# A change to a kernel

A Trainium2 kernel in raw Bass. Each change is traced through the code before it is run; then its result is given, and at the end why.

## The inputs

From the reference program:

~~~python
D_MODEL = 1024
BATCH = 1
SEQ = 2048
DEPTH = 2
CHUNK = 64
N_A_LAYERS = DEPTH // 2
N_B_LAYERS = DEPTH - N_A_LAYERS
RET_HEADS = 4
RET_QK_DIM = D_MODEL // RET_HEADS
RET_V_DIM = 2 * RET_QK_DIM
RET_WIDTH = RET_HEADS * RET_V_DIM
SWA_HEADS = 16
SWA_KV_HEADS = 2
SWA_GROUP = SWA_HEADS // SWA_KV_HEADS
SWA_HEAD_DIM = 64
SWA_WIDTH = SWA_HEADS * SWA_HEAD_DIM
WINDOW = 128
WINDOW_CHUNKS = WINDOW // CHUNK
ROPE_THETA = 10000.0
EPS = 1e-6
NEG_INF = -1e30
kernel_name = "yoco_retention_swa_sink_hybrid"
_drawn_inputs = setup_inputs
def setup_inputs(seed: int = 0) -> dict:
    key = jax.random.key(seed)
    ks = jax.random.split(key, 12)
    f32 = jnp.float32
    x = jax.random.normal(ks[0], (BATCH, SEQ, D_MODEL), f32)
    ret_norm = 1.0 + 0.02 * jax.random.normal(ks[1], (N_A_LAYERS, D_MODEL), f32)
    ret_w_in = jax.random.normal(ks[2], (N_A_LAYERS, D_MODEL, 2 * D_MODEL + 2 * RET_WIDTH), f32) * D_MODEL ** -0.5
    ret_w_out = jax.random.normal(ks[3], (N_A_LAYERS, RET_WIDTH, D_MODEL), f32) * RET_WIDTH ** -0.5
    kv_norm = 1.0 + 0.02 * jax.random.normal(ks[4], (D_MODEL,), f32)
    w_kv = jax.random.normal(ks[5], (D_MODEL, 2 * SWA_KV_HEADS * SWA_HEAD_DIM), f32) * D_MODEL ** -0.5
    swa_norm = 1.0 + 0.02 * jax.random.normal(ks[6], (N_B_LAYERS, D_MODEL), f32)
    swa_w_in = jax.random.normal(ks[7], (N_B_LAYERS, D_MODEL, 2 * SWA_WIDTH), f32) * D_MODEL ** -0.5
    swa_sinks = 2.0 + jax.random.normal(ks[8], (N_B_LAYERS, SWA_HEADS), f32)
    swa_w_out = jax.random.normal(ks[9], (N_B_LAYERS, SWA_WIDTH, D_MODEL), f32) * SWA_WIDTH ** -0.5
    final_norm = 1.0 + 0.02 * jax.random.normal(ks[10], (D_MODEL,), f32)
    return {"x": x, "ret_norm": ret_norm, "ret_w_in": ret_w_in, "ret_w_out": ret_w_out,
            "kv_norm": kv_norm, "w_kv": w_kv, "swa_norm": swa_norm, "swa_w_in": swa_w_in,
            "swa_sinks": swa_sinks, "swa_w_out": swa_w_out, "final_norm": final_norm}
def setup_inputs(seed=0):
    import zlib
    import numpy as np
    out = dict(_drawn_inputs(seed))
    spreads = {}
    factors = {'kv_norm': 8.0, 'swa_norm': 8.0, 'swa_sinks': 8.0, 'final_norm': 2.923}
    for name, (base, spread) in spreads.items():
        noise = np.random.default_rng([zlib.crc32(name.encode()), seed]).standard_normal(out[name].shape)
        drawn = base * np.exp(spread * noise) if base else spread * noise
        out[name] = __import__('jax').numpy.asarray(drawn.astype(out[name].dtype))
    for name, factor in factors.items():
        out[name] = (out[name] * factor).astype(out[name].dtype)
    return out
~~~

## The kernel

This version passes the check below. Parts that the changes do not touch are left out, as marked.

~~~python
from contextlib import ExitStack
import numpy as np
import concourse.bass as bass
from concourse import mybir
F32 = mybir.dt.float32
F32R = mybir.dt.float32r
I32 = mybir.dt.int32
ALU = mybir.AluOpType
ACT = mybir.ActivationFunctionType
AX_X = mybir.AxisListType.X
P = 128
SEQ, D = 2048, 1024
BT = 512
BLOCKS = SEQ // BT
TT = BT // P
KT = D // P
HEADS, DK, DV = 4, 256, 512
RC = 256
SH, SKV, SD = 16, 2, 64
# ... lines 20 to 26 stand in the diff
POST_CHUNKS = 14
KV, Q0, Q1, O0 = 0, 1, 5, 10
GATE_CHUNK = [3, 3, 4, 4, 7, 7, 8, 9]
HALF_CHUNKS = (8, 9)
# ... lines 31 to 33 left out
    def __init__(self, sem, head=0, post=0, unit=1, credit=0):
        self.sem, self.head, self.post = sem, head, post
        self.unit, self.credit = unit, credit
        self.total = HEADS * head + post
class Place:
    def __init__(self, section, b=0, h=None):
        self.section, self.b, self.h = section, b, h
    def __call__(self, c, n):
        if self.section == "start":
            return n * c.unit
        base = c.credit + n
        if self.section == "post":
            base += HEADS * c.head
        assert base > 0
        value = self.b * (c.total * c.unit) + base * c.unit
        if self.section == "head" and c.head:
            value = value + self.h * (c.head * c.unit)
        return value
def build(nc, x, x_t, stream, rope_a, rope_b, mask, ident, ret_cols, gains, sinks, fnorm, out):
    with ExitStack() as ctx:
        def sb(name, shape, dt=F32):
            return ctx.enter_context(nc.sbuf_tensor(name, shape, dt))
        def count(name, **kw):
            return Count(ctx.enter_context(nc.semaphore(name)), **kw)
        ps = ctx.enter_context(nc.psum_tensor("ps", [P, 8, 512], F32))
# ... lines 59 to 63 left out
        hres = sb("hres", [P, TT, D])
        xhi = sb("xhi", [P, KT, BT], F32R)
        xlo = sb("xlo", [P, KT, BT], F32R)
        state = sb("state", [P, HEADS * 2 * DV])
        kwin = sb("kwin", [P, SKV, 10, CH])
        vwin = sb("vwin", [P, 2, 2, TT, P], F32R)
        idt = sb("idt", [P, P])
        ones = sb("ones", [P, P])
        cosa = sb("cosa", [P, 2, BT])
        cosb = sb("cosb", [P, 2, TT * 32])
        tri = sb("tri", [P, 2 * RC])
        rcol = sb("rcol", [P, HEADS * 16])
# ... lines 76 to 89 stand in the diff
        ov2 = sb("ov2", [P, 4])
        ors = sb("ors", [P, 4])
# ... lines 92 to 107 left out
        vhl = [fr[:, 6144 + i * 2048:6144 + (i + 1) * 2048].rearrange("p (t e) -> p t e", t=TT) for i in range(2)]
# ... lines 109 to 112 left out
        ff = sb("ff", [P, 10240])
# ... lines 114 to 116 left out
        sg = ff[:, 2048:4096].rearrange("p (t e) -> p t e", t=TT)
# ... lines 118 to 122 left out
        rrow = cosa[:, 0, :]
        rdiag = ff[:, 8704:9216].rearrange("p (t k) -> p t k", t=TT)
        qrot = ff[:, 9216:9728]
        qsin = ff[:, 9728:10240]
# ... lines 127 to 138 stand in the diff
        w_stored = [count(f"w_stored{i}", head=4, post=7, unit=16) for i in range(2)]
        w_used = count("w_used", head=8, post=14, credit=2)
        ropes_loaded = count("ropes_loaded", post=2, unit=16, credit=2)
        x_loaded = count("x_loaded", post=1, unit=16, credit=1)
# ... lines 143 to 161 stand in the diff
        rrow_mm = count("inverse_rms_row", post=1)
# ... lines 163 to 170 left out
        v_hi = count("v_hi", head=4)
        v_lo = count("v_lo", head=4)
# ... lines 173 to 189 left out
        o_rstd = count("o_rstd", head=1)
# ... lines 191 to 194 left out
        g_silu = count("g_silu", head=4)
# ... lines 196 to 214 left out
        q2_tr = count("q_transposed", post=8)
        q2_out = count("q_stored", post=8)
        g2_mm = count("gate_tile", post=3)
        g2_scaled = count("gate_scaled", post=8)
        g2_silu = count("gate_silu", post=8)
        qk = count("qk", post=16)
# ... lines 221 to 238 left out
        h2_add = count("h_added_window", post=8, credit=5)
# ... lines 240 to 246 stand in the diff
            return [w[c % 2].rearrange("p (k n) -> p k n", k=kt) for w in (whi, wlo)]
        def chunk_gain(n):
            c = n - HEADS * HEAD_CHUNKS
            if c < 0 or c >= O0:
                return None
            if c == KV:
                return 1, 0, KT, CHUNK
            if c in (Q0, Q0 + 1, Q1, Q1 + 1):
                return 2, 4 * ((c - Q0) % 2), 4, CHUNK
# ... lines 256 to 264 stand in the diff
                post = n - HEADS * HEAD_CHUNKS
                row = n - (post > HALF_CHUNKS[0])
                first = CHUNK // 2 if post == HALF_CHUNKS[1] else 0
                return stream[row * P:(row + 1) * P, first:first + width(n)]
            def store_chunk(n):
# ... lines 270 to 280 stand in the diff
            for i in range(2):
                sp.wait_ge(w_stored[i].sem, 16 * (BLOCK_CHUNKS // 2))
            def load_split(at, c, src, width):
                sp.wait_ge(w_used.sem, at(w_used, c - 1))
                sp.dma_start(whl[c % 2][:, :, 0:width].bitcast(F32), src).then_inc(w_ready[c % 2].sem, 16)
            with sp.Fori(1, BLOCKS) as b:
# ... lines 287 to 291 left out
                for c in range(POST_CHUNKS):
                    n = HEADS * HEAD_CHUNKS + c
                    load_split(at, c, split_w[n * P:(n + 1) * P, :, 0:width(n)], width(n))
        @block.gpsimd
        def _(pool):
# ... lines 297 to 313 stand in the diff
                if n >= 2:
                    pool.wait_ge(w_stored[n % 2].sem, 16 * (n // 2))
                if chunk_gain(n) is None:
                    ins = pool.tensor_scalar(whi[n % 2], raw[n % 2][:, :], 1.0, 1.0, ALU.mult, ALU.mult)
                else:
                    norm, first_kt, kts, width = chunk_gain(n)
                    hi, src = [v[:, 0:width].rearrange("p (k n) -> p k n", k=kts) for v in (whi[n % 2], raw[n % 2])]
                    for k in range(kts):
# ... lines 322 to 344 stand in the diff
                pe.matmul(dst, lhs[0], rhs[0], start=start, stop=False)
                pe.matmul(dst, lhs[0], rhs[1], start=False, stop=False)
                return pe.matmul(dst, lhs[1], rhs[0], start=False, stop=stop)
            def over_tokens(t, bank, c, width, xs, first_kt, kts, start, stop):
                w = chunk_view(c, kts)
                for k in range(kts):
                    tok = slice(t * P, (t + 1) * P)
                    mm = three(ps[:, bank, 0:width], [v[:, first_kt + k, tok] for v in xs],
                               [v[:, k, 0:width] for v in w], start and k == 0, stop and k == kts - 1)
                return mm
# ... lines 355 to 390 stand in the diff
                            pe.wait_ge(rope_mul.sem, at(rope_mul, t + 2))
                        mm = over_tokens(t, t, 2, DV, xs, 0, 4, True, False)
                    mm.then_inc(w_used.sem, 1)
                    pe.wait_ge(rope_rot.sem, at(rope_rot, 4))
                    pe.wait_ge(h_add.sem, at(h_add, 0))
                    pe.wait_ge(h2_add.sem, at(h2_add, 0))
# ... lines 397 to 469 left out
                    for n in range(2):
                        w_wait(at, 7 + n - 1)
                        w = chunk_view(6 + n, 4)
                        for t in range(TT):
                            pe.wait_ge(yt_lo.sem, at(yt_lo, t + 1))
                            for e in range(4):
                                mm = three(ps[:, 4 * n + t, :], [v[:, e, t * P:(t + 1) * P] for v in ythl],
                                           [v[:, e, :] for v in w], e == 0, e == 3)
# ... lines 478 to 483 stand in the diff
                    if k == 4:
# ... lines 485 to 632 left out
                for n in range(2):
# ... lines 634 to 653 stand in the diff
                act.dma_start(xt[:, 4 * i:4 * i + 4, :],
                              x_t[bass.ds(blk * P, P), i * 4 * BT:(i + 1) * 4 * BT].rearrange("p (k t) -> p k t", k=4)
                              ).then_inc(xt_loaded[i].sem, 16)
            def load_ropes(blk):
                act.dma_start(cosa[:, :, :], rope_a[bass.ds(blk * P, P), :].rearrange("p (a t) -> p a t", a=2)).then_inc(ropes_loaded.sem, 16)
# ... lines 659 to 689 stand in the diff
                    act.wait_ge(rope_rot.sem, at(rope_rot, 2))
                    act.activation(qhl[0], rot, ACT.Copy).then_inc(q_hi.sem, 1)
                    act.wait_ge(rope_rot.sem, at(rope_rot, 4))
                    act.activation(khl[0], krot, ACT.Copy).then_inc(k_hi.sem, 1)
                    act.wait_ge(a_new.sem, at(a_new, 0))
                    act.sem_inc(passed, 1)
                    act.activation(rhl[0].rearrange("p d e -> p (d e)"), st, ACT.Copy, scale=col(12)).then_inc(r_hi.sem, 1)
                    act.wait_ge(kt_mm.sem, at(kt_mm, 1))
                    act.activation(kthl[0].rearrange("p t d -> p (t d)"), ps[:, 6:8, :].rearrange("p a c -> p (a c)"),
                                   ACT.Copy).then_inc(kt_hi.sem, 1)
                    act.wait_ge(s_mm.sem, at(s_mm, 2))
# ... lines 701 to 717 stand in the diff
                                       ACT.Copy).then_inc(yt_hi.sem, 1)
# ... lines 719 to 722 left out
                    for t in range(TT):
                        if t < 3:
# ... lines 725 to 731 stand in the diff
                if first:
# ... lines 733 to 746 stand in the diff
                for t in range(TT):
                    act.activation(vwin[:, 0, 1, t, :], ps[:, t, P:2 * P], ACT.Copy, scale=rstd[:, t:t + 1]).then_inc(v2_hi.sem, 1)
# ... lines 749 to 772 left out
                for s in range(18):
# ... lines 774 to 784 left out
                    if s >= 1 and s < 17:
# ... lines 786 to 788 left out
                        act.activation(pthl[0][:, (s - 1) % 2, :], ps[:, 6, :], ACT.Copy).then_inc(pt_hi.sem, 1)
# ... lines 790 to 792 left out
                    if s in (10, 11):
                        if s == 10:
                            act.wait_ge(y2.sem, at(y2, 16))
# ... lines 796 to 872 stand in the diff
                if chunk_gain(n) is None:
                    ins = dve.tensor_tensor(wlo[n % 2], raw[n % 2][:, :], whi[n % 2].bitcast(F32), ALU.subtract)
                else:
                    norm, first_kt, kts, width = chunk_gain(n)
                    lo, hi, src = [v[:, 0:width].rearrange("p (k n) -> p k n", k=kts) for v in (wlo[n % 2], whi[n % 2], raw[n % 2])]
                    for k in range(kts):
# ... lines 879 to 901 stand in the diff
                    r_flat = [r.rearrange("p d e -> p (d e)") for r in rhl]
                    def rope(n, dst):
                        both = [P, 2, BT]
                        dve.tensor_tensor(rot, ps[:, 2 * n:2 * n + 2, :], cosa[:, 0:1, :].broadcast_to(both), ALU.mult).then_inc(rope_mul.sem, 1)
                        dve.tensor_tensor(sinp, ps[:, 2 * n:2 * n + 2, :], cosa[:, 1:2, :].broadcast_to(both), ALU.mult).then_inc(rope_mul.sem, 1)
# ... lines 907 to 913 stand in the diff
                    dve.wait_ge(q_hi.sem, at(q_hi, 1))
                    less_hi(qhl[1], rot, qhl[0], q_lo)
                    if first:
# ... lines 917 to 924 left out
# ... lines 925 to 930 stand in the diff
                    for c in range(2):
                        dve.wait_ge(s_mm.sem, at(s_mm, c + 1))
                        dve.tensor_tensor(smask[:, c, :], ps[:, 4 + c, :], tri[:, :], ALU.mult).then_inc(s_masked.sem, 1)
# ... lines 934 to 938 left out
                    if first:
# ... lines 940 to 946 stand in the diff
                        dve.scalar_tensor_tensor(st, st, col(12), ps[:, 2 * c:2 * c + 2, :].rearrange("p d e -> p (d e)"),
                                                 ALU.mult, ALU.add).then_inc(a_new.sem, times)
# ... lines 949 to 982 left out
                    def add_to_h(n, t):
# ... lines 984 to 987 left out
                        cols = hres[:, t, n * 512:(n + 1) * 512]
# ... lines 989 to 994 stand in the diff
# ... lines 995 to 1010 left out
                if first:
# ... lines 1012 to 1018 stand in the diff
                dve.tensor_copy(vwin[SD:P, :, 0, 0, :], vwin[SD:P, :, 1, 3, :].bitcast(F32)).then_inc(v_carry.sem, 1)
                for k in range(KT):
                    dve.wait_ge(x_hi.sem, at(x_hi, k + 1))
# ... lines 1022 to 1028 stand in the diff
                spread(rstd, rdiag_done)
# ... lines 1030 to 1158 left out
                for f in range(4, 8):
                    dve.tensor_tensor(sgt[:, f, :], held[:, f - 4, :], sgt[:, f, :], ALU.mult).then_inc(y2_gated.sem, 1)
                for f in range(4, 8):
                    split_y(f)
# ... lines 1163 to 1169 stand in the diff
                    else:
# ... lines 1171 to 1197 stand in the diff
            one_block(BLOCKS - 1, False, True)
# ... lines 1199 to 1209 left out
    mask = (k * P + j <= i).astype(np.float32).reshape(P, 2 * RC)
    cols = np.zeros((P, HEADS, 16))
# ... lines 1212 to 1228 left out
        for base in (2 * D, 2 * D + HEADS * DV):
# ... lines 1230 to 1242 left out
    gains = np.stack([v.reshape(KT, P).T for v in (inputs["ret_norm"][0], inputs["kv_norm"], inputs["swa_norm"][0])], axis=1)
    s = inputs["swa_sinks"][0].reshape(SKV, 2, 2, 2).transpose(3, 1, 2, 0).reshape(2, 1, 8)
    sinks = np.broadcast_to(s, (2, CH, 8)).reshape(P, 2, 4)
# ... lines 1246 to 1262 left out
~~~

## The check

Each version is built for the chip and then run in the instruction-level simulator with its race detector on. The run must end, and the outputs must be finite and agree with the reference within bounds. A version can fail by a data race, a semaphore race, a deadlock, NaN or inf, wrong values, a read of memory that it has not written, or a refusal by the build. The simulator fills memory that was never written with NaN and refuses most reads of bytes that still belong to an earlier tile.

## Change 1, to the kernel above

~~~diff
--- before.py
+++ after.py
@@ -20,7 +20,7 @@
 CH = 64
 NCH = BT // CH
 EPS = 1e-6
-RSQRT_STEPS = 15
+X_ORDER = (4, 5, 6, 7, 0, 1, 2, 3)
 NEG = -1e30
 CHUNK = 2048
 HEAD_CHUNKS = 8
@@ -76,14 +76,15 @@
         gain = sb("gain", [P, 3, KT])
         sink = sb("sink", [P, 2, 4])
         nprev = sb("nprev", [P, 1])
-        mhalf = sb("mhalf", [P, 4])
+        mhalf = sb("mhalf", [P, 16])
         ssq = sb("ssq", [P, 4])
         rstd = sb("rstd", [P, 4])
         ms = sb("ms", [P, 4])
-        nwa = sb("nwa", [P, 4])
-        xms = sb("xms", [P, 4])
+        xssq = sb("xssq", [P, 16])
+        xms = sb("xms", [P, 16])
+        xall = sb("xall", [P, 16])
         xrstd = sb("xrstd", [P, 4])
-        nwb = sb("nwb", [P, 4])
+        vcol = sb("vcol", [P, HEADS, 4])
         bst = sb("bst", [P, TT, 6])
         mv = sb("mv", [P, TT, 2])
         ov = sb("ov", [P, 4])
@@ -127,12 +128,12 @@
         fn = ff[:, 9216:10240]
         xt = ff[:, 0:4096].rearrange("p (k t) -> p k t", k=KT)
         held = ff[:, 0:2048].rearrange("p (f t) -> p f t", f=4)
-        sqacc = ff[:, 8192:8704]
-        xrow = sqacc
-        sqtmp = ff[:, 9216:10240].rearrange("p (a t) -> p a t", a=2)
-        squares = ff[:, 0:4096].rearrange("p (t d) -> p t d", t=TT)
+        squares = ff[:, 4096:8192].rearrange("p (t d) -> p t d", t=TT)
+        xtok = ff[:, 6144:10240].rearrange("p (t d) -> p t d", t=TT)
         consts = count("consts_loaded")
         inits = count("memory_initialised")
+        mhalf_set = count("exponent_set")
+        gain_loaded = count("gains_loaded")
         w_loaded = [count(f"w_loaded{i}", head=4, post=7, unit=16) for i in range(2)]
         w_hi = count("w_hi", head=8, post=14)
         w_ready = [count(f"w_ready{i}", head=4, post=7, unit=16) for i in range(2)]
@@ -143,19 +144,20 @@
         out_stored = count("out_stored", post=4, unit=16, credit=1)
         fn_loaded = count("fn_loaded", post=1, unit=16)
         xt_loaded = [count(f"xt_loaded{i}", post=1, unit=16, credit=1) for i in range(2)]
-        sq_done = count("x_squares", post=8, credit=8)
-        sq_added = count("x_squares_added", post=7, credit=7)
-        ss_mm = count("x_square_sums", post=1, credit=1)
-        xms_done = count("x_mean_squares", post=1, credit=1)
-        xrstd_done = count("x_inverse_rms", post=1, credit=1)
+        xsq_sum = count("x_square_sums", post=1)
+        xtok_loaded = count("x_rows_loaded", post=1, unit=16)
+        xms_done = count("x_mean_squares", post=1)
+        xrstd_done = count("x_inverse_rms", post=1)
         xdiag_done = count("x_inverse_rms_spread", post=1, credit=1)
         xrow_mm = count("x_inverse_rms_row", post=1, credit=1)
-        xrow_done = count("x_inverse_rms_row_stored", post=1, credit=1)
-        xn_done = count("x_normed", post=8, credit=8)
+        ropes_scaled = count("ropes_scaled", post=1, credit=1)
+        vcol_step = count("x_inverse_rms_chosen", post=1, credit=1)
+        vcol_done = count("v_scales", post=1, credit=1)
         x_hi = count("x_hi", post=16, credit=8)
         x_lo = count("x_lo", post=16, credit=8)
         sq_sum = count("sq_sum", post=8)
-        rsqrt_step = count("rsqrt_step", post=2 * RSQRT_STEPS)
+        ms_done = count("mean_squares", post=2)
+        rstd_done = count("inverse_rms", post=2)
         ht_done = count("h_transposed", post=8)
         cosb_scaled = count("cosb_scaled", post=1)
         rdiag_done = count("inverse_rms_spread", post=1)
@@ -240,7 +242,7 @@
         fin = count("final_normed", post=4)
         nprev_set = count("nprev_set", post=1, credit=1)
         credited = [w_used, out_stored, a_new, o_mm, h_add, h2_add, nprev_set]
-        INITS, CONSTS = 7, 5
+        INITS, CONSTS = 6, 4
         passed = ctx.enter_context(nc.semaphore("waits_passed"))
         block = ctx.enter_context(nc.Block())
         def chunk_view(c, kt):
@@ -256,9 +258,7 @@
             return 2, 0, KT, CHUNK // 2 if c in HALF_CHUNKS else CHUNK
         @block.sync
         def _(sp):
-            for dst, src in ((idt[:, :], ident), (tri[:, :], mask), (rcol[:, :], ret_cols),
-                             (gain[:, :, :], gains), (sink[:, :, :], sinks)):
-                sp.dma_start(dst, src).then_inc(consts.sem, 16)
+            sp.dma_start(gain[:, :, :], gains).then_inc(gain_loaded.sem, 16)
             def width(n):
                 return CHUNK // 2 if n - HEADS * HEAD_CHUNKS in HALF_CHUNKS else CHUNK
             def raw_source(n):
@@ -270,11 +270,13 @@
                 sp.wait_ge(w_ready[n % 2].sem, 16 * (n // 2 + 1))
                 sp.dma_start(split_w[n * P:(n + 1) * P, :, 0:width(n)],
                              whl[n % 2][:, :, 0:width(n)].bitcast(F32)).then_inc(w_stored[n % 2].sem, 16)
-            sp.wait_ge(inits.sem, 1)
             for n in range(BLOCK_CHUNKS):
                 if n >= 2:
                     sp.wait_ge(w_ready[n % 2].sem, 16 * (n // 2))
                 sp.dma_start(raw[n % 2][:, 0:width(n)], raw_source(n)).then_inc(w_loaded[n % 2].sem, 16)
+                if n == 0:
+                    for dst, src in ((idt[:, :], ident), (rcol[:, :], ret_cols), (tri[:, :], mask), (sink[:, :, :], sinks)):
+                        sp.dma_start(dst, src).then_inc(consts.sem, 16)
                 if n >= 1:
                     store_chunk(n - 1)
             store_chunk(BLOCK_CHUNKS - 1)
@@ -297,17 +299,18 @@
             for n, c in enumerate(credited):
                 pool.memset(junk[:, n:n + 1], 0.0).then_inc(c.sem, c.credit * c.unit)
             pool.memset(junk[:, len(credited):len(credited) + 1], 0.0).then_inc(inits.sem, 1)
-            pool.memset(mhalf[:, :], -0.5).then_inc(inits.sem, 1)
+            pool.memset(mhalf[:, :], -0.5).then_inc(mhalf_set.sem, 1)
             pool.memset(ones[:, :], 1.0).then_inc(inits.sem, 1)
             pool.memset(nprev[:, :], NEG).then_inc(inits.sem, 1)
-            pool.memset(state[:, :], 0.0).then_inc(inits.sem, 1)
-            pool.memset(kwin[:, :, :, :], 0.0).then_inc(inits.sem, 1)
-            pool.memset(vwin[:, :, :, :, :].bitcast(F32), 0.0).then_inc(inits.sem, 1)
-            pool.wait_ge(inits.sem, INITS)
-            pool.wait_ge(consts.sem, 16 * CONSTS)
-            def x_root(at):
-                pool.wait_ge(xms_done.sem, at(xms_done, 1))
-                pool.tensor_tensor(xrstd[:, :], xms[:, :], mhalf[:, :], ALU.pow).then_inc(xrstd_done.sem, 1)
+            pool.wait_ge(mhalf_set.sem, 1)
+            pool.wait_ge(gain_loaded.sem, 16)
+            def x_root(n):
+                cols = slice(4, 16) if n else slice(0, 4)
+                pool.wait_ge(xms_done.sem, n + 1)
+                pool.tensor_tensor(xall[:, cols], xms[:, cols], mhalf[:, cols], ALU.pow).then_inc(xrstd_done.sem, 1)
+            def h_root(at, n):
+                pool.wait_ge(ms_done.sem, at(ms_done, n))
+                pool.tensor_tensor(rstd[:, :], ms[:, :], mhalf[:, 0:4], ALU.pow).then_inc(rstd_done.sem, 1)
             def round_chunk(n):
                 pool.wait_ge(w_loaded[n % 2].sem, 16 * (n // 2 + 1))
                 pool.wait_ge(w_used.sem, n + 1)
@@ -322,23 +325,37 @@
                         ins = pool.tensor_scalar(hi[:, k, :], src[:, k, :], gain[:, norm, first_kt + k:first_kt + k + 1], 1.0, ALU.mult, ALU.mult)
                 ins.then_inc(w_hi.sem, 1)
             round_chunk(0)
-            x_root(Place("start"))
+            pool.memset(vwin[:, :, :, :, :].bitcast(F32), 0.0).then_inc(inits.sem, 1)
             def o_root(at):
                 pool.wait_ge(o_var.sem, at(o_var, 1))
-                pool.tensor_tensor(ors[:, :], ov2[:, :], mhalf[:, :], ALU.pow).then_inc(o_rstd.sem, 1)
+                pool.tensor_tensor(ors[:, :], ov2[:, :], mhalf[:, 0:4], ALU.pow).then_inc(o_rstd.sem, 1)
             for h in range(HEADS):
                 for c in range(HEAD_CHUNKS):
                     if h > 0 or c > 0:
                         round_chunk(h * HEAD_CHUNKS + c)
+                    if h == 0 and c == 1:
+                        x_root(0)
+                    if h == 3 and c == 6:
+                        x_root(1)
                     if c == 5:
                         o_root(Place("head", 0, h))
             for c in range(POST_CHUNKS):
                 round_chunk(HEADS * HEAD_CHUNKS + c)
-            x_root(Place("post", 0))
-            with pool.Fori(1, BLOCKS) as b:
+                if c == Q0:
+                    h_root(Place("post", 0), 1)
+            h_root(Place("post", 0), 2)
+            with pool.Fori(1, BLOCKS - 1) as b:
                 with pool.Fori(0, HEADS) as h:
                     o_root(Place("head", b, h))
-                x_root(Place("post", b))
+                h_root(Place("post", b), 1)
+                h_root(Place("post", b), 2)
+            with pool.Fori(0, HEADS) as h:
+                o_root(Place("head", BLOCKS - 1, h))
+            at = Place("post", BLOCKS - 1)
+            h_root(at, 1)
+            for t in range(TT):
+                pool.wait_ge(ms_done.sem, at(ms_done, 2 + t))
+                pool.tensor_tensor(rstd[:, t:t + 1], ms[:, t:t + 1], mhalf[:, 0:1], ALU.pow).then_inc(rstd_done.sem, 1)
         @block.tensor
         def _(pe):
             def three(dst, lhs, rhs, start, stop):
@@ -355,36 +372,32 @@
             xs = [xhi, xlo]
             def w_wait(at, c):
                 pe.wait_ge(w_ready[c % 2].sem, at(w_ready[c % 2], c // 2 + 1))
-            def next_square_sums(at):
-                pe.wait_ge(sq_added.sem, at(sq_added, 7))
-                for t in range(TT):
-                    mm = pe.matmul(ps[:, 0, t:t + 1], sqacc[:, t * P:(t + 1) * P], ones[:, 0:1], start=True, stop=True)
-                mm.then_inc(ss_mm.sem, 1)
-            def next_rms_row(at):
+            def next_rms_row(at, bank):
                 pe.wait_ge(xdiag_done.sem, at(xdiag_done, 1))
                 for t in range(TT):
-                    mm = pe.matmul(ps[:, 0, t * P:(t + 1) * P], rdiag[:, t, :], idt[:, :], start=True, stop=True)
+                    mm = pe.matmul(ps[:, bank, t * P:(t + 1) * P], rdiag[:, t, :], idt[:, :], start=True, stop=True)
                 mm.then_inc(xrow_mm.sem, 1)
-            pe.wait_ge(consts.sem, 16 * CONSTS)
-            pe.wait_ge(inits.sem, INITS)
-            next_square_sums(Place("start"))
-            next_rms_row(Place("start"))
             def one_block(b, first, last):
-                with pe.Fori(0, HEADS) as h:
+                def one_head(h, begin=False):
                     at = Place("head", b, h)
                     pe.wait_ge(h_add.sem, at(h_add, -4))
                     pe.wait_ge(h2_add.sem, at(h2_add, -4))
-                    pe.wait_ge(xrow_done.sem, at(xrow_done, 0))
+                    if not begin:
+                        pe.wait_ge(ropes_scaled.sem, at(ropes_scaled, 0))
                     for c in (0, 1):
                         w_wait(at, c)
                         w = chunk_view(c, KT)
-                        for k in range(KT):
+                        for n, k in enumerate(X_ORDER):
                             if c == 0:
-                                pe.wait_ge(x_lo.sem, at(x_lo, k + 1 - KT))
+                                pe.wait_ge(x_lo.sem, at(x_lo, n + 1 - KT))
                             for f in range(2):
                                 mm = three(ps[:, 2 * c + f, :], [v[:, k, f * P:(f + 1) * P] for v in w],
-                                           [v[:, k, :] for v in xs], k == 0, k == KT - 1)
+                                           [v[:, k, :] for v in xs], n == 0, n == KT - 1)
                         mm.then_inc(w_used.sem, 1)
+                        if begin and c == 0:
+                            pe.wait_ge(consts.sem, 16 * CONSTS)
+                            pe.wait_ge(inits.sem, INITS)
+                            next_rms_row(Place("start"), 4)
                     w_wait(at, 3 - 1)
                     for t in range(TT):
                         if t % 2 == 0:
@@ -478,6 +491,10 @@
                             mm.then_inc(out_mm.sem if t < 3 else w_used.sem, 1)
                             if n == 0 and t == 0:
                                 transpose_y(3)
+                if first:
+                    one_head(0, True)
+                with pe.Fori(1 if first else 0, HEADS) as h:
+                    one_head(h)
                 at = Place("post", b)
                 pe.wait_ge(h_add.sem, at(h_add, -4))
                 for k in range(KT):
@@ -634,20 +651,18 @@
                     w_wait(at, O0 + 3 + n - 1)
                     for t in range(TT):
                         window_out(n, 1, t)
-                        if n == 0 and t == 1:
+                        if n == 0 and t == 3 and not last:
                             pe.wait_ge(h2_add.sem, at(h2_add, 1))
-                            next_square_sums(at)
-                        if n == 0 and t == 3:
-                            next_rms_row(at)
+                            next_rms_row(at, 0)
             one_block(0, True, False)
             with pe.Fori(1, BLOCKS - 1) as b:
                 one_block(b, False, False)
             one_block(BLOCKS - 1, False, True)
         @block.scalar
         def _(act):
-            def square_sums(at, first):
-                for t in range(TT):
-                    if first == 4:
+            def square_sums(at, final):
+                for t in range(TT):
+                    if final:
                         act.wait_ge(h2_add.sem, at(h2_add, 5 + t))
                     act.activation(squares[:, t, :], hres[:, t, :], ACT.Square, accum_out=ssq[:, t:t + 1]).then_inc(sq_sum.sem, 1)
             def load_xt(i, blk):
@@ -659,31 +674,38 @@
                 act.dma_start(cosb[:, :, :], rope_b[bass.ds(blk * P, P), :].rearrange("p (a t) -> p a t", a=2)).then_inc(ropes_loaded.sem, 16)
             def load_x(blk):
                 act.dma_start(hres[:, :, :], x[bass.ds(blk * BT, BT), :].rearrange("(t p) d -> p t d", p=P)).then_inc(x_loaded.sem, 16)
-            def next_squares(at):
-                for n in range(KT):
-                    k = (n + 4) % KT
-                    if k % 4 == 0:
-                        act.wait_ge(xt_loaded[k // 4].sem, at(xt_loaded[k // 4], 1))
-                    if n >= 3:
-                        act.wait_ge(sq_added.sem, at(sq_added, n - 2))
-                    dst = sqacc if n == 0 else sqtmp[:, n % 2, :]
-                    act.activation(dst, xt[:, k, :], ACT.Square).then_inc(sq_done.sem, 1)
-            def next_hi(at):
-                for k in range(KT):
-                    act.wait_ge(xn_done.sem, at(xn_done, k + 1))
+            def next_hi(at, half):
+                act.wait_ge(xt_loaded[half].sem, at(xt_loaded[half], 1))
+                for k in range(4 * half, 4 * half + 4):
                     act.activation(xhi[:, k, :], xt[:, k, :], ACT.Copy, scale=gain[:, 0, k:k + 1]).then_inc(x_hi.sem, 1)
+            def load_rows(blk):
+                act.dma_start(xtok, x[blk * BT:(blk + 1) * BT, :].rearrange("(t p) d -> p t d", p=P)).then_inc(xtok_loaded.sem, 16)
+            def row_squares(blk):
+                act.wait_ge(xtok_loaded.sem, 16 * blk)
+                for t in range(TT):
+                    ins = act.activation(xtok[:, t, :], xtok[:, t, :], ACT.Square, accum_out=xssq[:, 4 * blk + t:4 * blk + t + 1])
+                ins.then_inc(xsq_sum.sem, 1)
             load_xt(1, 0)
             load_xt(0, 0)
-            next_squares(Place("start"))
+            load_x(0)
             load_ropes(0)
-            load_x(0)
+            load_rows(1)
+            act.wait_ge(gain_loaded.sem, 16)
+            next_hi(Place("start"), 1)
+            next_hi(Place("start"), 0)
+            act.wait_ge(x_loaded.sem, 16 * 2)
+            for t in range(TT):
+                ins = act.activation(ps[:, 6:8, :].rearrange("p a c -> p (a c)"), hres[:, t, :], ACT.Square, accum_out=xssq[:, t:t + 1])
+            ins.then_inc(xsq_sum.sem, 1)
             act.wait_ge(consts.sem, 16 * CONSTS)
             act.wait_ge(inits.sem, INITS)
-            next_hi(Place("start"))
+            def store_out(blk):
+                for t in range(TT):
+                    act.wait_ge(fin.sem, Place("post", blk)(fin, t + 1))
+                    act.dma_start(out[bass.ds(blk * BT + t * P, P), :], hres[:, t, :]).then_inc(out_stored.sem, 16)
             def one_block(b, first, last):
-                def one_head(h):
+                def one_head(h, seam=False):
                     at = Place("head", b, h)
-                    n0 = h * HEAD_CHUNKS if first else None
                     col = lambda n: rcol[:, bass.ds(h * 16 + n, 1)]
                     st = state[:, bass.ds(h * (2 * DV), 2 * DV)]
                     act.wait_ge(o_mm.sem, at(o_mm, 0))
@@ -701,17 +723,28 @@
                     for c in range(2):
                         act.wait_ge(s_masked.sem, at(s_masked, c + 1))
                         act.activation(shl[0][:, c].rearrange("p k q -> p (k q)"), smask[:, c, :], ACT.Copy).then_inc(s_hi.sem, 1)
+                    if seam:
+                        store_out(b - 1)
+                    act.wait_ge(vcol_done.sem, at(vcol_done, 0))
                     for t in range(TT):
                         if t < 3:
                             act.wait_ge(v_mm.sem, at(v_mm, t + 1))
                         else:
                             act.wait_ge(w_used.sem, at(w_used, 4))
                         act.sem_inc(passed, 1)
-                        act.activation(vhl[0][:, t, :], ps[:, t, :], ACT.Copy, scale=col(t)).then_inc(v_hi.sem, 1)
+                        act.activation(vhl[0][:, t, :], ps[:, t, :], ACT.Copy, scale=vcol[:, h, t:t + 1]).then_inc(v_hi.sem, 1)
                     act.wait_ge(a_new.sem, at(a_new, 1))
                     act.wait_ge(o_cross.sem, at(o_cross, 1))
                     act.sem_inc(passed, 1)
                     act.activation(rhl[0].rearrange("p d e -> p (d e)"), st, ACT.Copy, scale=col(12)).then_inc(r_hi.sem, 1)
+                    if seam:
+                        act.wait_ge(out_stored.sem, Place("post", b - 1)(out_stored, 4))
+                        load_x(b)
+                    if first and h < BLOCKS - 1:
+                        row_squares(h + 1)
+                        if h + 2 < BLOCKS:
+                            act.wait_ge(xsq_sum.sem, h + 2)
+                            load_rows(h + 2)
                     def yt_to_hi(t):
                         act.wait_ge(yt_mm.sem, at(yt_mm, t + 1))
                         act.activation(ythl[0][:, :, t * P:(t + 1) * P], ps[:, 4 + t, :].rearrange("p (e c) -> p e c", e=4),
@@ -725,7 +758,7 @@
                             act.wait_ge(g_mm.sem, at(g_mm, t + 1))
                         else:
                             act.wait_ge(w_used.sem, at(w_used, 6))
-                        act.activation(sg[:, t, :], ps[:, t, :], ACT.Silu).then_inc(g_silu.sem, 1)
+                        act.activation(sg[:, t, :], ps[:, t, :], ACT.Silu, scale=xrstd[:, t:t + 1]).then_inc(g_silu.sem, 1)
                         if t >= 1:
                             yt_to_hi(t - 1)
                     yt_to_hi(3)
@@ -733,14 +766,14 @@
                     for h in range(HEADS):
                         one_head(h)
                 else:
-                    with act.Fori(0, HEADS) as h:
+                    one_head(0, True)
+                    with act.Fori(1, HEADS) as h:
                         one_head(h)
-                n0 = HEADS * HEAD_CHUNKS
                 at = Place("post", b)
                 for k in range(KT):
                     act.wait_ge(ht_done.sem, at(ht_done, k + 1))
                     act.activation(xhi[:, k, :], ps[:, k, :], ACT.Copy).then_inc(x_hi.sem, 1)
-                square_sums(at, 0)
+                square_sums(at, False)
                 act.activation(kwin[:, :, 5, :], kwin[:, :, 9, :], ACT.Copy).then_inc(k_carry.sem, 1)
                 act.wait_ge(k_parts.sem, at(k_parts, 2))
                 act.wait_ge(v_carry.sem, at(v_carry, 1))
@@ -796,77 +829,54 @@
                         split_y(2 * (s - 10))
                         split_y(2 * (s - 10) + 1)
                     if s == 16:
-                        act.wait_ge(qk.sem, at(qk, 16))
-                        load_xt(1, b + 1)
-                        act.wait_ge(g2_scaled.sem, at(g2_scaled, 8))
-                        load_ropes(b + 1)
+                        if not last:
+                            act.wait_ge(qk.sem, at(qk, 16))
+                            load_xt(1, b + 1)
+                            act.wait_ge(g2_scaled.sem, at(g2_scaled, 8))
+                            load_ropes(b + 1)
+                        act.wait_ge(q2_tr.sem, at(q2_tr, 8))
+                        act.dma_start(fn[:, :], fnorm.partition_broadcast(P)).then_inc(fn_loaded.sem, 16)
                 for f in range(4, 8):
                     act.wait_ge(y2_gated.sem, at(y2_gated, f - 3))
                     split_y(f)
-                load_xt(0, b + 1)
-                next_squares(at)
                 if not last:
-                    next_hi(at)
-                act.wait_ge(sq_added.sem, at(sq_added, 7))
-                act.dma_start(fn[:, :], fnorm.partition_broadcast(P)).then_inc(fn_loaded.sem, 16)
-                square_sums(at, 4)
-                for t in range(TT):
-                    act.wait_ge(fin.sem, at(fin, t + 1))
-                    act.dma_start(out[bass.ds(b * BT + t * P, P), :], hres[:, t, :]).then_inc(out_stored.sem, 16)
-                if not last:
-                    act.wait_ge(out_stored.sem, at(out_stored, 4))
-                    load_x(b + 1)
+                    load_xt(0, b + 1)
+                    next_hi(at, 1)
+                    next_hi(at, 0)
+                square_sums(at, True)
+                if last:
+                    store_out(b)
             one_block(0, True, False)
             with act.Fori(1, BLOCKS - 1) as b:
                 one_block(b, False, False)
             one_block(BLOCKS - 1, False, True)
             act.wait_ge(out_stored.sem, 16 * (1 + 4 * BLOCKS))
-            act.wait_ge(ropes_loaded.sem, 16 * (2 + 2 * BLOCKS))
         @block.vector
         def _(dve):
             def less_hi(dst, src, hi, c):
                 return dve.tensor_tensor(dst, src, hi.bitcast(F32), ALU.subtract).then_inc(c.sem, 1)
             def scaled_less_hi(dst, src, scale, hi, c):
                 return dve.scalar_tensor_tensor(dst, src, scale, hi.bitcast(F32), ALU.mult, ALU.subtract).then_inc(c.sem, 1)
-            def inverse_root(at, n, squares):
-                base = n * RSQRT_STEPS
-                def step(i, ins):
-                    ins.then_inc(rsqrt_step.sem, 1)
-                    dve.wait_ge(rsqrt_step.sem, at(rsqrt_step, base + i))
+            def mean_square(at, n, squares):
                 dve.wait_ge(sq_sum.sem, at(sq_sum, squares))
-                step(1, dve.tensor_scalar(ms[:, :], ssq[:, :], 1.0 / D, EPS, ALU.mult, ALU.add))
-                step(2, dve.tensor_scalar(nwa[:, :].bitcast(I32), ms[:, :].bitcast(I32), 1, None, ALU.logical_shift_right))
-                step(3, dve.tensor_scalar(nwb[:, :].bitcast(I32), nwa[:, :].bitcast(I32), -1.0, float(0x5F3759DF), ALU.mult, ALU.add))
-                for i in range(3):
-                    src, dst = nwb, rstd if i == 2 else nwb
-                    step(4 * i + 4, dve.tensor_tensor(nwa[:, :], src[:, :], src[:, :], ALU.mult))
-                    step(4 * i + 5, dve.tensor_tensor(nwa[:, :], nwa[:, :], ms[:, :], ALU.mult))
-                    step(4 * i + 6, dve.tensor_scalar(nwa[:, :], nwa[:, :], -0.5, 1.5, ALU.mult, ALU.add))
-                    step(4 * i + 7, dve.tensor_tensor(dst[:, :], src[:, :], nwa[:, :], ALU.mult))
-            def add_next_squares(at):
-                for k in range(1, KT):
-                    dve.wait_ge(sq_done.sem, at(sq_done, k + 1))
-                    if k > 1:
-                        dve.wait_ge(sq_added.sem, at(sq_added, k - 1))
-                    dve.tensor_tensor(sqacc, sqacc, sqtmp[:, k % 2, :], ALU.add).then_inc(sq_added.sem, 1)
-            def next_mean_square(at):
-                dve.wait_ge(ss_mm.sem, at(ss_mm, 1))
-                dve.tensor_scalar(xms[:, :], ps[:, 0, 0:4], 1.0 / D, EPS, ALU.mult, ALU.add).then_inc(xms_done.sem, 1)
+                dve.tensor_scalar(ms[:, :], ssq[:, :], 1.0 / D, EPS, ALU.mult, ALU.add).then_inc(ms_done.sem, 1)
             def spread(root, c):
                 dve.tensor_tensor(rdiag, ones[:, :].unsqueeze(1).broadcast_to([P, TT, P]),
                                   root[:, :].unsqueeze(2).broadcast_to([P, TT, P]), ALU.mult).then_inc(c.sem, 1)
-            def spread_next_root(at):
-                dve.wait_ge(xrstd_done.sem, at(xrstd_done, 1))
+            def next_root(at, blk):
+                dve.tensor_copy(xrstd[:, :], xall[:, bass.ds(blk * 4, 4)]).then_inc(vcol_step.sem, 1)
+                dve.wait_ge(vcol_step.sem, at(vcol_step, 1))
+                dve.tensor_tensor(vcol[:, :, :], rcol[:, :].rearrange("p (h c) -> p h c", h=HEADS)[:, :, 0:4],
+                                  xrstd[:, :].unsqueeze(1).broadcast_to([P, HEADS, 4]), ALU.mult).then_inc(vcol_done.sem, 1)
                 spread(xrstd, xdiag_done)
-            def next_norm(at, k):
-                if k == 0:
-                    dve.wait_ge(xrow_mm.sem, at(xrow_mm, 1))
-                    dve.tensor_copy(xrow, ps[:, 0, :]).then_inc(xrow_done.sem, 1)
-                    dve.wait_ge(xrow_done.sem, at(xrow_done, 1))
-                dve.tensor_tensor(xt[:, k, :], xt[:, k, :], xrow, ALU.mult).then_inc(xn_done.sem, 1)
-            def next_lo(at, first, k):
-                dve.wait_ge(x_hi.sem, at(x_hi, first + k + 1))
-                dve.wait_ge(xn_done.sem, at(xn_done, k + 1))
+            def scale_ropes(at, bank):
+                dve.wait_ge(ropes_loaded.sem, at(ropes_loaded, 2))
+                dve.wait_ge(xrow_mm.sem, at(xrow_mm, 1))
+                dve.tensor_tensor(cosa[:, :, :], cosa[:, :, :], ps[:, bank:bank + 1, :].broadcast_to([P, 2, BT]),
+                                  ALU.mult).then_inc(ropes_scaled.sem, 1)
+            def next_lo(at, first, n):
+                k = X_ORDER[n]
+                dve.wait_ge(x_hi.sem, at(x_hi, first + n + 1))
                 scaled_less_hi(xlo[:, k, :], xt[:, k, :], gain[:, 0, k:k + 1], xhi[:, k, :], x_lo)
             def split_chunk(n):
                 dve.wait_ge(w_hi.sem, n + 1)
@@ -879,23 +889,33 @@
                         ins = dve.scalar_tensor_tensor(lo[:, k, :], src[:, k, :], gain[:, norm, first_kt + k:first_kt + k + 1],
                                                        hi[:, k, :].bitcast(F32), ALU.mult, ALU.subtract)
                 ins.then_inc(w_ready[n % 2].sem, 16)
+            dve.memset(state[:, :], 0.0).then_inc(inits.sem, 1)
+            dve.memset(kwin[:, :, :, :], 0.0).then_inc(inits.sem, 1)
             at = Place("start")
-            add_next_squares(at)
+            split_chunk(0)
+            for n in range(KT):
+                next_lo(at, 0, n)
+            dve.wait_ge(xsq_sum.sem, 1)
+            dve.tensor_scalar(xms[:, 0:4], xssq[:, 0:4], 1.0 / D, EPS, ALU.mult, ALU.add).then_inc(xms_done.sem, 1)
+            split_chunk(1)
             dve.wait_ge(consts.sem, 16 * CONSTS)
             dve.wait_ge(inits.sem, INITS)
-            split_chunk(0)
-            next_mean_square(at)
-            spread_next_root(at)
-            next_norm(at, 0)
-            for k in range(KT):
-                if k + 1 < KT:
-                    next_norm(at, k + 1)
-                next_lo(at, 0, k)
+            dve.wait_ge(xrstd_done.sem, 1)
+            next_root(at, 0)
+            scale_ropes(at, 4)
+            def norm_tile(blk, t, roots):
+                dve.wait_ge(rstd_done.sem, Place("post", blk)(rstd_done, roots))
+                dve.scalar_tensor_tensor(hres[:, t, :], hres[:, t, :], rstd[:, t:t + 1], fn[:, :],
+                                         ALU.mult, ALU.mult).then_inc(fin.sem, 1)
+            def final_norm(blk):
+                dve.wait_ge(fn_loaded.sem, Place("post", blk)(fn_loaded, 1))
+                for t in range(TT):
+                    norm_tile(blk, t, 2)
             def one_block(b, first, last):
-                def one_head(h):
+                def one_head(h, seam=False):
                     at = Place("head", b, h)
                     n0 = h * HEAD_CHUNKS if first else None
-                    if first:
+                    if first and h > 0:
                         split_chunk(n0 + 1)
                     col = lambda n, m=1: rcol[:, bass.ds(h * 16 + n, m)]
                     st = state[:, bass.ds(h * (2 * DV), 2 * DV)]
@@ -907,7 +927,7 @@
                         dve.wait_ge(rope_mul.sem, at(rope_mul, 2 * n + 2))
                         dve.tensor_tensor(dst[:, 0, :], rot[:, 0, :], sinp[:, 1, :], ALU.subtract).then_inc(rope_rot.sem, 1)
                         dve.tensor_tensor(dst[:, 1, :], rot[:, 1, :], sinp[:, 0, :], ALU.add).then_inc(rope_rot.sem, 1)
-                    dve.wait_ge(ropes_loaded.sem, at(ropes_loaded, 0))
+                    dve.wait_ge(ropes_scaled.sem, at(ropes_scaled, 0))
                     dve.wait_ge(w_used.sem, at(w_used, 1))
                     rope(0, rot)
                     dve.wait_ge(rope_rot.sem, at(rope_rot, 2))
@@ -925,6 +945,8 @@
                     scaled_less_hi(r_flat[1], st, col(12), r_flat[0], r_lo)
                     if first:
                         split_chunk(n0 + 3)
+                    if seam:
+                        final_norm(b - 1)
                     dve.wait_ge(kt_hi.sem, at(kt_hi, 1))
                     less_hi(kthl[1].rearrange("p t d -> p (t d)"), ps[:, 6:8, :].rearrange("p a c -> p (a c)"),
                             kthl[0].rearrange("p t d -> p (t d)"), kt_lo)
@@ -940,7 +962,7 @@
                         split_chunk(n0 + 4)
                     for t in range(TT):
                         dve.wait_ge(v_hi.sem, at(v_hi, t + 1))
-                        scaled_less_hi(vhl[1][:, t, :], ps[:, t, :], col(t), vhl[0][:, t, :], v_lo)
+                        scaled_less_hi(vhl[1][:, t, :], ps[:, t, :], vcol[:, h, t:t + 1], vhl[0][:, t, :], v_lo)
                     def state_update(c, times=1):
                         dve.wait_ge(u_mm.sem, at(u_mm, c + 1))
                         dve.wait_ge(r_lo.sem, at(r_lo, c + 1))
@@ -989,6 +1011,9 @@
                         dve.tensor_tensor(cols, cols, ps[:, 4 * n + t, :], ALU.add).then_inc(h_add.sem, 1)
                     if first:
                         split_chunk(n0 + 6)
+                    if first and h == 3:
+                        dve.wait_ge(xsq_sum.sem, 4)
+                        dve.tensor_scalar(xms[:, 4:16], xssq[:, 4:16], 1.0 / D, EPS, ALU.mult, ALU.add).then_inc(xms_done.sem, 1)
                     dve.wait_ge(x_loaded.sem, at(x_loaded, 0))
                     gate_y(0)
                     gate_y(1)
@@ -1012,7 +1037,8 @@
                     for h in range(HEADS):
                         one_head(h)
                 else:
-                    with dve.Fori(0, HEADS) as h:
+                    one_head(0, True)
+                    with dve.Fori(1, HEADS) as h:
                         one_head(h)
                 n0 = HEADS * HEAD_CHUNKS
                 at = Place("post", b)
@@ -1022,7 +1048,8 @@
                     less_hi(xlo[:, k, :], ps[:, k, :], xhi[:, k, :], x_lo)
                 if first:
                     split_chunk(n0 + Q0)
-                inverse_root(at, 0, 4)
+                mean_square(at, 1, 4)
+                dve.wait_ge(rstd_done.sem, at(rstd_done, 1))
                 tab = cosb[:, :, :].rearrange("p a (t c) -> p a t c", t=TT)
                 dve.tensor_tensor(tab, tab, rstd[:, :].unsqueeze(1).unsqueeze(3).broadcast_to([P, 2, TT, 32]),
                                   ALU.mult).then_inc(cosb_scaled.sem, 1)
@@ -1163,7 +1190,12 @@
                 if first:
                     split_chunk(n0 + O0 + 2)
                     split_chunk(n0 + O0 + 3)
-                add_next_squares(at)
+                if not last:
+                    if first:
+                        dve.wait_ge(xrstd_done.sem, 2)
+                    next_root(at, b + 1)
+                    for n in range(4):
+                        next_lo(at, 8, n)
                 def add_to_h2(n, t):
                     if t < 3:
                         dve.wait_ge(o2_mm.sem, at(o2_mm, 3 * n + t + 1))
@@ -1171,27 +1203,32 @@
                         dve.wait_ge(w_used.sem, at(w_used, O0 + 3 + n))
                     cols = hres[:, t, n * 512:(n + 1) * 512]
                     dve.tensor_tensor(cols, cols, ps[:, 4 * n + t, :], ALU.add).then_inc(h2_add.sem, 1)
-                add_to_h2(0, 0)
-                add_to_h2(0, 1)
-                next_mean_square(at)
-                spread_next_root(at)
-                add_to_h2(0, 2)
-                add_to_h2(0, 3)
+                for t in range(TT):
+                    add_to_h2(0, t)
+                    if not last:
+                        next_lo(at, 8, 4 + t)
                 if not last:
-                    next_norm(at, 0)
-                for k in range(KT):
-                    if not last:
-                        if k + 1 < KT:
-                            next_norm(at, k + 1)
-                        next_lo(at, 8, k)
-                    if k % 2 == 1:
-                        add_to_h2(1, k // 2)
-                inverse_root(at, 1, 8)
-                dve.wait_ge(h2_add.sem, at(h2_add, 8))
-                dve.wait_ge(fn_loaded.sem, at(fn_loaded, 1))
-                for t in range(TT):
-                    dve.scalar_tensor_tensor(hres[:, t, :], hres[:, t, :], rstd[:, t:t + 1], fn[:, :],
-                                             ALU.mult, ALU.mult).then_inc(fin.sem, 1)
+                    scale_ropes(at, 0)
+                    for t in range(TT):
+                        add_to_h2(1, t)
+                    mean_square(at, 2, 8)
+                else:
+                    def mean_square_of(t):
+                        dve.wait_ge(sq_sum.sem, at(sq_sum, 5 + t))
+                        dve.tensor_scalar(ms[:, t:t + 1], ssq[:, t:t + 1], 1.0 / D, EPS, ALU.mult, ALU.add).then_inc(ms_done.sem, 1)
+                    add_to_h2(1, 0)
+                    add_to_h2(1, 1)
+                    mean_square_of(0)
+                    add_to_h2(1, 2)
+                    mean_square_of(1)
+                    dve.wait_ge(fn_loaded.sem, at(fn_loaded, 1))
+                    norm_tile(b, 0, 2)
+                    add_to_h2(1, 3)
+                    mean_square_of(2)
+                    norm_tile(b, 1, 3)
+                    mean_square_of(3)
+                    norm_tile(b, 2, 4)
+                    norm_tile(b, 3, 5)
             one_block(0, True, False)
             with dve.Fori(1, BLOCKS - 1) as b:
                 one_block(b, False, False)
~~~

### Trace

1. Hunks in order.
- Constants: `RSQRT_STEPS` goes, `X_ORDER` comes.
- Tiles: `mhalf`, `xssq`, `xms`, `xall` are [P,16]; `vcol` is [P,4,4]; `nwa` and `nwb` go.
- Views of `ff`: `squares` moves to 4096:8192, `xtok` takes 6144:10240; `sqacc`, `xrow`, `sqtmp` go.
- Semaphores: `mhalf_set`, `gain_loaded`, `xsq_sum`, `xtok_loaded`, `ropes_scaled`, `vcol_step`, `vcol_done`, `ms_done`, `rstd_done` are new. `INITS` is 6, `CONSTS` is 4.
- SP: gains load first, the other constants after chunk 0, the `inits` wait goes.
- Pool: `pow` roots through `x_root(n)` and `h_root`; the zero fills of `state` and `kwin` leave.
- PE: head 0 of block 0 is peeled, K order follows `X_ORDER`, the row of inverse rms goes to bank 4 or 0.
- ACT: x is split unnormalised; row squares for blocks 1 to 3 run inside block 0's heads; output stores move to a seam.
- DVE: fills `state` and `kwin`, scales ropes and V by the inverse rms, final norm at the seam, per-tile norm in the last block.

2. `INITS`: is the count still met? The increments are the junk column, `ones`, `nprev`, `vwin` on Pool (4), and `state`, `kwin` on DVE (2). That is 6. `consts` receives `idt`, `rcol`, `tri`, `sink`: 4 x 16. Both agree.

3. Early Pool and SP work: does `round_chunk(0)` read an unloaded gain or run before `mhalf`? Pool waits `mhalf_set` 1 and `gain_loaded` 16 first. `w_used` has credit 2 from the junk memsets, so `pool.wait_ge(w_used.sem, n + 1)` passes for n = 0 and 1, and later chunks wait for PE. SP's chunk 0 load had only the `inits` wait in front of it; it writes `raw[0]`, whose definition is left out.

4. `X_ORDER`: does PE read an xlo tile that is not yet split? ACT does `next_hi(Place("start"), 1)`, tiles 4 to 7, then half 0. DVE's `next_lo(at, 0, n)` takes `X_ORDER[n]` after `x_hi` n+1. PE waits `at(x_lo, n + 1 - KT)`, which with credit 8 is n+1 in block 0. At n = 0 all three mean tile 4, at n = 4 tile 0, at n = 7 tile 3. DVE's read of `gain` follows ACT's `gain_loaded` wait through `x_hi`. Consistent.

5. ACT's start, by hand. It issues `load_xt(1, 0)`, `load_xt(0, 0)`, `load_x(0)`, `load_ropes(0)`, `load_rows(1)`. It then waits for the gains, does both `next_hi` calls, and reaches `act.wait_ge(x_loaded.sem, 16 * 2)`.
`load_x` issues one DMA with `.then_inc(x_loaded.sem, 16)`. So far exactly one `load_x` has run, and the semaphore can hold 16. Does something else supply the second 16?
- `count("x_loaded", post=1, unit=16, credit=1)` has credit 1. Pool's memset loop pays credits only for `credited = [w_used, out_stored, a_new, o_mm, h_add, h2_add, nprev_set]`; `x_loaded` is absent.
- The credit stands for the start load itself. DVE's head wait `at(x_loaded, 0)` is b*16 + 16, so block 0 asks 16, block 1 asks 32. One load per block.
- `load_rows` increments `xtok_loaded`, `load_ropes` increments `ropes_loaded`, `load_xt` increments `xt_loaded`. None feeds this semaphore.
- The next `load_x` is `load_x(b)` in the seam of block 1, on the same ACT stream, after this wait.
The wait for 32 therefore depends on an instruction that stands behind it. Could a partial count reach 32? A DMA adds its 16 in total, as the Trainium skill states for DMA completion semaphores: only the remainder up to 16 is written early, never more.

6. Who else stops? ACT never runs the Square over `hres`, so `xsq_sum` stays 0. DVE passes `split_chunk(0)` and eight `next_lo`, then stops at `dve.wait_ge(xsq_sum.sem, 1)`. Pool finishes chunk 1 and stops in `x_root(0)` at `xms_done` 1. PE finishes chunk 0 of head 0 and stops in `next_rms_row(Place("start"), 4)`, since `xdiag_done` comes from DVE. SP stops on the chunk it cannot store, as `w_ready[1]` is set by DVE's `split_chunk(1)`. Nothing moves ACT.

7. Does a race or NaN come before that stop? Up to it, DVE writes `state`, `kwin`, `wlo`, `xlo`; ACT writes `xhi`; Pool writes `whi`, `vwin` and the constants; PE writes banks 0 and 1. The DMA writes of `xt` (ff 0:4096) and `xtok` (6144:10240) are disjoint. The printed lines show no unordered pair there; the placement of `raw`, `whi` and `wlo` is left out.

8. Beyond the stop: `rdiag` is ff 8704:9216, which lies inside `xtok` row tile 2 (8192:9216). `load_rows(1)` is issued at the start, while DVE's `spread(xrstd, xdiag_done)` writes `rdiag` there and PE reads it. DVE waits only on `xsq_sum` 1 and `xrstd_done`, not on `xtok_loaded`, and `row_squares(1)` reads the rows later. That would be a race between the DMA and DVE, and would spoil the block 1 sums. It lies behind the `xsq_sum` wait of step 6, so execution does not get there.

9. The remaining places. `ropes_loaded`: start waits 32, block 0's post waits (2+2)*16 = 64, and loads total 32 per block; it agrees. `rstd_done` in block 3: Pool adds 1 + 4, and DVE waits for 2, 3, 4, 5 over 3*2; it agrees. `xsq_sum`: 1 at start, then 1 for each of heads 0 to 2, and DVE waits for 4 at head 3; it agrees. The Pool `pow` operands are all SBUF tiles. `scale_ropes` takes one PSUM input beside `cosa` in SBUF, which is legal for DVE.

10. Weighing. The ACT wait for 32 on `x_loaded` has only 16 ever issued ahead of it, on every schedule, and all engines end up behind it. The `rdiag`/`xtok` overlap is real but later. The forecast is a hang at the start of the kernel, with the possible doubt that a left-out line adds to `x_loaded`, which its own counts do not allow for.

Verdict before the run: it deadlocks (chance of passing: 3 in 100).

### Result

The version deadlocked.

~~~text
DeadlockException: Deadlock detected!
simulate(): machine quiescent with 50 timeline(s) still parked — deadlock:
  core 0 I-436: parked on SemWait { wait: SyncWait { sync_type: semaphore, id: 120, ant_name: Some("x_mean_squares"), wait_mode: sem_ge_imm, wait_value: Some(1), wait_reg: None }, receive_overhead_ns: 35 }
  core 0 I-6262: parked on SemWait { wait: SyncWait { sync_type: semaphore, id: 113, ant_name: Some("x_loaded"), wait_mode: sem_ge_imm, wait_value: Some(32), wait_reg: None }, receive_overhead_ns: 8 }
  core 0 I-64: parked on SemWait { wait: SyncWait { sync_type: semaphore, id: 108, ant_name: Some("w_ready1"), wait_mode: sem_ge_imm, wait_value: Some(16), wait_reg: None }, receive_overhead_ns: 0 }
  core 0 I-7898: parked on SemWait { wait: SyncWait { sync_type: semaphore, id: 118, ant_name: Some("x_square_sums"), wait_mode: sem_ge_imm, wait_value: Some(1), wait_reg: None }, receive_overhead_ns: 7 }
[cut]
~~~

## Trying a fix

Step 5 found it: x_loaded, parked at 32, gets only 16 from load_x(0). The parked waits on x_square_sums, x_mean_squares and w_ready1 follow; the message is cut. Step 8's overlap also needs repair: load_rows(1) must follow the last read of rdiag, signalled by xrow_mm.

~~~diff
--- before.py
+++ after.py
@@ -690,9 +690,8 @@
             load_x(0)
             load_ropes(0)
-            load_rows(1)
             act.wait_ge(gain_loaded.sem, 16)
             next_hi(Place("start"), 1)
             next_hi(Place("start"), 0)
-            act.wait_ge(x_loaded.sem, 16 * 2)
+            act.wait_ge(x_loaded.sem, 16)
             for t in range(TT):
                 ins = act.activation(ps[:, 6:8, :].rearrange("p a c -> p (a c)"), hres[:, t, :], ACT.Square, accum_out=xssq[:, t:t + 1])
@@ -700,4 +699,6 @@
             act.wait_ge(consts.sem, 16 * CONSTS)
             act.wait_ge(inits.sem, INITS)
+            act.wait_ge(xrow_mm.sem, 1)
+            load_rows(1)
             def store_out(blk):
                 for t in range(TT):
~~~

The wait for 16 is met by load_x(0), so ACT publishes xsq_sum. The added wait for xrow_mm 1 needs DVE's spread and PE's row, neither of which needs ACT beyond that point, so no cycle arises; it orders the xtok DMA after both uses of rdiag. What remains uncertain is whether left-out ff views overlap xtok in the heads, and whether the unreached seams of stores and norms hide another fault. Chance of passing: 73 in 100.

The patched version failed with a data race.

~~~text
RaceCondition: Single-core race (core 0)
WRITE(ps) without proper synchronization with prior op WRITE(ps) which is Activation instruction #14, but this WRITE is only synchronized with Activation instructions through #0.
Prior Instruction I-6261 : ACT Activation wait:S[x_loaded]>=16 out=[dt.float32@ps_set+3072:[[4096, 128], [1, 1024]], dt.float32@xssq_set:[[16, 128], [1, 1]]] in=[dt.float32@hres_set:[[4096, 128], [1, 1024]], 0, 1, 0] func=ActivationFunctionType.Square 
Current Instruction I-6262 : ACT Activation out=[dt.float32@ps_set+3072:[[4096, 128], [1, 1024]], dt.float32@xssq_set+1:[[16, 128], [1, 1]]] in=[dt.float32@hres_set+1024:[[4096, 128], [1, 1024]], 0, 1, 0] func=ActivationFunctionType.Square 
~~~

### A second try, on top of the first

The first fault is gone: I-6261 shows x_loaded>=16 passed. A fault that it hid now shows. The start loop runs Square four times, each writing ps[:, 6:8, :] as scratch; the first two, I-6261 and I-6262, carry output offset 3072 alike. Only the last increments xsq_sum, and no ACT wait stands between them, so the second write is not ordered after the first; ACT's issue order does not satisfy the check. The change's activation line set it off. One repair is a scratch place for each t. xtok[:, t, :] supplies four, as row_squares does, and is free before load_rows(1). DVE waits for xsq_sum before it writes rdiag, and ACT's xrow_mm wait follows that chain before the row DMA. Four waits on xsq_sum would instead need changed xsq_sum counts.

~~~diff
--- before.py
+++ after.py
@@ -695,5 +695,5 @@
             act.wait_ge(x_loaded.sem, 16)
             for t in range(TT):
-                ins = act.activation(ps[:, 6:8, :].rearrange("p a c -> p (a c)"), hres[:, t, :], ACT.Square, accum_out=xssq[:, t:t + 1])
+                ins = act.activation(xtok[:, t, :], hres[:, t, :], ACT.Square, accum_out=xssq[:, t:t + 1])
             ins.then_inc(xsq_sum.sem, 1)
             act.wait_ge(consts.sem, 16 * CONSTS)
~~~

The four squares now write disjoint 1024-column rows of ff, and both later writers of those bytes, DVE's rdiag and the DMA of load_rows(1), wait behind xsq_sum 1. No count or space changes. The risk is a left-out tile sharing ff 6144:10240 at the start or in the heads, or another unordered pair in the post section and seam, which no run has reached yet. Chance of passing: 75 in 100.

The patched version passed the check.

The run confirms the patched version under the check; it was not run on a chip. The two tries together cure the deadlock and the overlapping scratch writes. Only the sums in `xssq` are used from the four squares; no printed line reads what they left in `ps`, so the second try changes no value that the printed code uses, and removes the overlap that the check refuses. The wait for `xrow_mm`, which no run tested alone, gives up the early row load. That `xtok` is free at the start was a guess at left-out `ff` views. "Both later writers of those bytes" is too few: `squares`, `qrot`, `qsin` and `fn` also share columns with `xtok` and are written later. "Four waits" is wrong: three would separate four writes. "The last read of rdiag" holds only for the start; the post section reads it again.

## Why change 1 failed

Rule, from the code: a wait must be reachable from increments that do not stand behind it. The credit of 1 on `x_loaded` stands for `load_x(0)` itself. Before the change ACT had no wait on `x_loaded` at the start.

Second rule, from the race report: under the check, two ACT writes to the same bytes need a wait or an explicit drain between them. The old squares alternated in `sqtmp` behind `sq_added` waits.

A chip would hang at the first fault too (not run): the count cannot reach 32, and the Trainium skill lists unsatisfiable semaphore waits among the causes of hangs.

The trace in hindsight. The forecast was right. Steps 5 and 6 decided it. Step 8 is false in one phrase: "DVE waits only on `xsq_sum` 1 and `xrstd_done`". DVE also waits on `consts`, `inits` and `vcol_step` before the spread, though none of these orders the row load. The overlap itself holds, but no run shows that race; the patched version orders it by `xrow_mm` 1. The trace did not name the four squares that share one PSUM scratch, which stood behind the deadlock and showed in the first try's run. The result settles step 10's doubt that a left-out line adds to `x_loaded`.

To carry over. When a change adds an early wait on a counted DMA semaphore, add up only the increments issued before it or by streams that do not depend on it, and check whether a declared credit is paid separately or stands for the first load itself. Then read on behind the stop: to pass the check, an ACT loop that reuses one scratch output needs a wait or an explicit drain between its writes, or a separate place for each.
